# A change to a kernel

A Trainium2 kernel in raw Bass. Each change is traced through the code before it is run; then its result is given, and at the end why.

## The inputs

From the reference program:

~~~python
D_MODEL = 1024
BATCH = 1
SEQ = 2048
DEPTH = 1
CHUNK = 64
N_META = 16
PREFIX_LEN = 128
HEAD_DIM = 64
A_HEADS = 8
A_KV_HEADS = 2
A_GROUP = A_HEADS // A_KV_HEADS
WINDOW = 128
WINDOW_CHUNKS = WINDOW // CHUNK
B_HEADS = 8
Q_BLOCK = 128
D_MIX = (A_HEADS + B_HEADS) * HEAD_DIM
N_BUCKETS = 32
MAX_DISTANCE = 128
N_GROUPS = 4
EXPERTS_PER_GROUP = 8
N_EXPERTS = N_GROUPS * EXPERTS_PER_GROUP
TOP_K_IN_GROUP = 2
D_EXPERT = 512
MOE_BLOCK = 128
LN_EPS = 1e-5
DN_ALPHA = (2 * DEPTH) ** 0.25
DN_BETA = (8 * DEPTH) ** -0.25
N_IN = 2 * A_HEADS * 0 + A_HEADS * HEAD_DIM + 2 * A_KV_HEADS * HEAD_DIM + 3 * B_HEADS * HEAD_DIM + B_HEADS
kernel_name = "hybrid_swa_sink_fox_hmoe_block"
_drawn_inputs = setup_inputs
def setup_inputs(seed: int = 0) -> dict:
    key = jax.random.key(seed)
    ks = jax.random.split(key, 24)
    f32 = jnp.float32
    def nrm(k, shape, scale):
        return jax.random.normal(k, shape, f32) * scale
    return {
        'x': nrm(ks[0], (BATCH, SEQ, D_MODEL), 1.0),
        'meta': nrm(ks[1], (N_META, D_MODEL), 1.0),
        'ln_in_g': 1.0 + nrm(ks[2], (D_MODEL,), 0.02),
        'ln_in_b': nrm(ks[3], (D_MODEL,), 0.02),
        'rel_bias': nrm(ks[4], (N_BUCKETS, A_HEADS), 0.5),
        'w_in': nrm(ks[5], (DEPTH, D_MODEL, N_IN), D_MODEL ** -0.5),
        'b_f': jnp.linspace(1.0, 6.0, B_HEADS, dtype=f32)[None, :] + nrm(ks[6], (DEPTH, B_HEADS), 0.1),
        'sinks': nrm(ks[7], (DEPTH, A_HEADS), 0.5),
        'w_o': nrm(ks[8], (DEPTH, D_MIX, D_MODEL), D_MIX ** -0.5 * DN_BETA),
        'ln1_g': 1.0 + nrm(ks[9], (DEPTH, D_MODEL), 0.02),
        'ln1_b': nrm(ks[10], (DEPTH, D_MODEL), 0.02),
        'w_rg': nrm(ks[11], (DEPTH, D_MODEL, N_GROUPS), D_MODEL ** -0.5),
        'b_rg': nrm(ks[12], (DEPTH, N_GROUPS), 0.01),
        'w_re': nrm(ks[13], (DEPTH, D_MODEL, N_EXPERTS), D_MODEL ** -0.5),
        'b_re': nrm(ks[14], (DEPTH, N_EXPERTS), 0.01),
        'w_e_gate': nrm(ks[15], (DEPTH, N_EXPERTS, D_MODEL, D_EXPERT), D_MODEL ** -0.5),
        'w_e_up': nrm(ks[16], (DEPTH, N_EXPERTS, D_MODEL, D_EXPERT), D_MODEL ** -0.5),
        'w_e_down': nrm(ks[17], (DEPTH, N_EXPERTS, D_EXPERT, D_MODEL), D_EXPERT ** -0.5 * DN_BETA),
        'ln2_g': 1.0 + nrm(ks[18], (DEPTH, D_MODEL), 0.02),
        'ln2_b': nrm(ks[19], (DEPTH, D_MODEL), 0.02),
    }
def setup_inputs(seed=0):
    import zlib
    import numpy as np
    out = dict(_drawn_inputs(seed))
    spreads = {}
    factors = {'meta': 8.022,
     'sinks': 64.0,
     'b_rg': 7.108,
     'b_re': 19.711,
     'ln2_g': 8.469,
     'ln2_b': 8.271}
    for name, (base, spread) in spreads.items():
        noise = np.random.default_rng([zlib.crc32(name.encode()), seed]).standard_normal(out[name].shape)
        drawn = base * np.exp(spread * noise) if base else spread * noise
        out[name] = __import__('jax').numpy.asarray(drawn.astype(out[name].dtype))
    for name, factor in factors.items():
        out[name] = (out[name] * factor).astype(out[name].dtype)
    return out
~~~

## The kernel

This version passes the check below. Parts that the changes do not touch are left out, as marked.

~~~python
import math
from contextlib import ExitStack
import concourse.bass as bass
from concourse import mybir
ALU = mybir.AluOpType
ACT = mybir.ActivationFunctionType
AX = mybir.AxisListType
F32 = mybir.dt.float32
F32R = mybir.dt.float32r
I32 = mybir.dt.int32
U32 = mybir.dt.uint32
P = 128
D = 1024
KT = D // P
# ... lines 15 to 17 left out
TILES = SEQ // P
# ... lines 19 to 29 left out
ALPHA = 2 ** 0.25
N_GROUPS = 4
# ... lines 32 to 34 left out
NEG = -1e30
# ... lines 36 to 48 left out
def wait(engine, sem, value):
    if isinstance(value, int) and value <= 0:
        return
    engine.wait_ge(sem, value)
# ... lines 53 to 57 left out
    def sb(self, name, shape, dt=F32):
        return self.ctx.enter_context(self.nc.sbuf_tensor(f"{self.phase}_{name}", shape, dt))
    def ps(self, name, shape, dt=F32):
        return self.ctx.enter_context(self.nc.psum_tensor(f"{self.phase}_{name}", shape, dt))
    def sem(self, name):
        self.cleared.append(self.nc.alloc_semaphore(name=f"{self.phase}_{name}"))
        return self.cleared[-1]
# ... lines 65 to 81 left out
    tiles, at = {}, 0
    for name, rows, shape in (("k_first", P, (A_KV, WINDOW_FIRST)), ("q_raw", P, (WINDOW_QUERIES, A_HEADS, P)),
                              ("v_cur", P, (WINDOW_VALUES, A_KV, HD + 1)),
                              ("v_prev", META + CHUNK, (WINDOW_VALUES, A_KV, HD + 1)),
                              ("bias", P, (A_HEADS, WINDOW_SPAN)), ("bias0", P, (A_HEADS, WINDOW_SPAN)),
                              ("far", P, (A_HEADS,)), ("sink", P, (A_HEADS,))):
# ... lines 88 to 100 left out
        for half in range(2):
# ... lines 102 to 104 left out
    q_raw, slot = window_tiles(ahead)["q_raw"], n % WINDOW_QUERIES
    for half in range(2):
# ... lines 107 to 110 left out
    tiles, slot = window_tiles(ahead), n % WINDOW_VALUES
    start = max(0, n * P - CHUNK)
    for tile, a, b, first in ((tiles["v_cur"], 0, P, META + n * P), (tiles["v_prev"], 0, META, 0),
                              (tiles["v_prev"], META, META + CHUNK, META + start)):
# ... lines 115 to 121 left out
    for tensor, col, width, rel in ((win["bias"], META, WINDOW_SPAN - META, META - prev), (win["bias0"], 0, META, -META),
                                    (win["bias0"], prev, P, 0)):
# ... lines 124 to 126 left out
def phase_project(nc, sems, ident, t, gates, ahead):
    with ExitStack() as ctx:
# ... lines 129 to 143 left out
        rstd = m.sb("rstd", [P, 2])
# ... lines 145 to 156 left out
        logits = m.sb("logits", [P, 5, B_HEADS])
# ... lines 158 to 163 left out
        ps_hT = m.ps("ps_hT", [P, KT, P])
# ... lines 165 to 214 left out
        for sb in range(SBS):
# ... lines 216 to 246 left out
        def _(sp):
# ... lines 248 to 284 left out
            for sb in range(SBS):
                for i in range(QK):
                    if sb + 1 < SBS and i in NORM_AT:
                        load_x(tile_n(4 * (sb + 1) + NORM_AT[i]))
                    if starts_group(i):
                        G = group_of(sb, i) + 2
# ... lines 291 to 370 left out
        def _(act):
# ... lines 372 to 436 left out
            for sb in range(SBS):
# ... lines 438 to 440 left out
                for i in range(QK):
# ... lines 442 to 455 left out
                    if ends_group(i):
                        G = group_of(sb, i) + 2
# ... lines 458 to 462 left out
        def _(dve):
# ... lines 464 to 534 left out
            for sb in range(SBS):
# ... lines 536 to 541 left out
                for i in range(QK):
                    if sb + 1 < SBS and i in NORM_AT:
                        norm(tile_n(4 * (sb + 1) + NORM_AT[i]))
                    if ends_group(i):
                        G = group_of(sb, i) + 2
# ... lines 547 to 663 left out
    half = N_BUCKETS // 2
# ... lines 665 to 683 left out
    row, first = (A_KV + h) * HD, SBT + META
    for i, cols in enumerate((slice(0, first), slice(first, TOK))):
        for half in range(2):
            sp.dma_start(k_raw[half * HD:half * HD + HD, cols], t["kT"][row:row + HD, cols]).then_inc(ahead["k_in"][i], 16)
    row = (A_HEADS + h) * HD
    for i, cols in enumerate((slice(0, SBT), slice(SBT, SEQ))):
        for half in range(2):
            sp.dma_start(q_raw[half * HD:half * HD + HD, cols], t["qT"][row:row + HD, cols]).then_inc(ahead["q_in"][i], 16)
    cols = slice((A_KV + h) * HD, (A_KV + h + 1) * HD)
    sp.dma_start(v_raw[:, 0:TILES], t["v"][META:TOK, cols].rearrange("(b p) d -> p b d", p=P)).then_inc(ahead["v_in"], 16)
    sp.dma_start(v_raw[0:META, TILES], t["v"][0:META, cols]).then_inc(ahead["v_in"], 16)
def phase_window(nc, sems, ident, t, gates, ahead):
    with ExitStack() as ctx:
# ... lines 697 to 701 left out
        S_BANKS, T_BANKS = 3, 3
# ... lines 703 to 710 left out
        top = m.sb("top", [P, 3, A_HEADS])
# ... lines 712 to 745 left out
        summed = m.sem("summed")
# ... lines 747 to 756 left out
        def is_tile(n):
            return 0 <= n < TILES
# ... lines 759 to 800 left out
            def body(n):
                if n > 0 and is_tile(n + 1):
                    queries_low(n + 1)
                if n < TILES // QUAD - 1:
                    keys_low(n + 1)
                if is_tile(n - 3):
                    store(n - 3)
# ... lines 808 to 844 left out
            def body(n):
                if n < TILES // QUAD - 1:
                    keys_high(n + 1)
                if n == 3:
                    act.wait_ge(dstep, 1)
                    nc.scalar.activation(fa[:], forget[:], ACT.Abs).then_inc(fstep, 1)
                if n == 4:
                    act.wait_ge(fstep, 1)
                    nc.scalar.activation(fa[:], fa[:], ACT.Exp, scale=-1.0).then_inc(fstep, 1)
                if n == 5:
                    act.wait_ge(fstep, 2)
                    nc.scalar.activation(fa[:], fa[:], ACT.Ln, bias=one[:]).then_inc(fstep, 1)
                for half in range(2):
                    if is_tile(n - 1):
                        exponentials(n - 1, half)
                    if half == 0 and is_tile(n - 3):
                        copy_outputs(n - 3, 1)
                    if is_tile(n - 2):
                        copy_turned(n - 2, half)
                if is_tile(n - 1):
                    sink_exponentials(n - 1)
                if is_tile(n + 2):
                    queries_high(n + 2)
                if is_tile(n - 2):
                    copy_outputs(n - 2, 0)
# ... lines 870 to 1001 left out
            def body(n):
                if is_tile(n):
                    scores(n, 0)
                if is_tile(n - 3):
                    values(n - 3, 1)
                if is_tile(n):
                    scores(n, 1)
                    scores(n, 2)
                if is_tile(n - 3):
                    turn_back(n - 3, 0)
                if is_tile(n - 2):
                    turn(n - 2, 0)
                    turn(n - 2, 1)
                if is_tile(n):
                    scores(n, 3)
                if is_tile(n - 3):
                    turn_back(n - 3, 1)
                if is_tile(n - 2):
                    turn(n - 2, 2)
                    values(n - 2, 0)
                    turn(n - 2, 3)
# ... lines 1023 to 1031 left out
    half = keys // 2 // P * P
# ... lines 1033 to 1035 left out
def phase_forget(nc, sems, ident, t, ahead):
    with ExitStack() as ctx:
# ... lines 1038 to 1042 left out
        R_BANKS, T_BANKS = 3, 4
# ... lines 1044 to 1048 left out
        rows, pieces, blocks = [], [], []
# ... lines 1050 to 1106 left out
        summed = m.sem("summed")
# ... lines 1108 to 1229 left out
        def _(act):
# ... lines 1231 to 1247 left out
            def exponential(r):
# ... lines 1249 to 1252 left out
                at = row_at[g][j] + key
                here = s[g % 2][:, at:at + width]
# ... lines 1255 to 1283 left out
        def _(dve):
# ... lines 1285 to 1298 left out
            def maxima(r):
# ... lines 1300 to 1309 left out
                at = row_at[g][j] + key
# ... lines 1311 to 1323 left out
            def divide(n):
# ... lines 1325 to 1333 left out
                nc.vector.tensor_tensor(o[:, n % 2], out[:, :, 0:HD], inv[:, n % 2].unsqueeze(2).to_broadcast([P, 4, HD]),
                                        ALU.mult).then_inc(o_ready, 1)
            nc.vector.tensor_tensor(pair_sum[:], ident[:, 0:HD], ident[:, HD:P], ALU.add).then_inc(cleared, 1)
# ... lines 1337 to 1357 left out
        def _(pe):
# ... lines 1359 to 1364 left out
            def scores(r):
# ... lines 1366 to 1373 left out
                last = key + width == P * (i + 1) + META
# ... lines 1375 to 1380 left out
            def turn(k):
# ... lines 1382 to 1385 left out
                for j in range(skip // P, 4):
                    if b == TILES:
                        pe.wait_ge(probs, pieces_before[n] + sum(len(row_pieces(4 * g + i)) for i in range(j + 1)))
                    at = row_at[g][j] + (0 if b == TILES else META + b * P)
# ... lines 1390 to 1411 left out
            for what, which in steps():
                if what == "block":
                    turn(which)
                    for k in (which - LAG - 1, which - LAG):
                        held = k > 0 and blocks[k][1] == TILES
                        if k >= 0 and held == (k < which - LAG):
# ... lines 1418 to 1420 left out
                elif what == "scores":
                    scores(which)
# ... lines 1423 to 1429 stand in the diff
            "el": m.sb("c_el", [P, count, N_EXPERTS]), "cand": m.sb("c_cand", [P, count, N_EXPERTS]),
            "first": m.sb("c_first", [P, count]), "second": m.sb("c_second", [P, count, N_EXPERTS])}
def choose_group(v, then, logits, left_g, route, s, lo, hi):
    G, E, K = N_GROUPS, PER_GROUP, hi - lo
    gl = logits["g"][:, lo:hi]
    xl = logits["x"][:].rearrange("p (g e) t -> p t g e", g=G)[:, lo:hi]
    top = route["top_group"][:, lo:hi]
    by_group = s["el"][:].rearrange("p t (g e) -> p t g e", g=G)
    then(v.tensor_reduce(top, gl, AX.X, ALU.max))
    then(v.tensor_tensor(s["cand_g"][:], gl, top.unsqueeze(2).to_broadcast([P, K, G]), ALU.is_equal))
    then(v.tensor_tensor(s["cand_g"][:], s["cand_g"][:], left_g[:].unsqueeze(1).to_broadcast([P, K, G]), ALU.mult))
    then(v.tensor_reduce(s["first_g"][:], s["cand_g"][:], AX.X, ALU.max))
    then(v.tensor_tensor(s["group"][:], s["cand_g"][:], s["first_g"][:].unsqueeze(2).to_broadcast([P, K, G]), ALU.is_equal))
# ... lines 1443 to 1461 stand in the diff
    with ExitStack() as ctx:
        m = Space(nc, ctx, "mix", sems)
        NR = N_GROUPS + N_EXPERTS
        gain = m.sb("gain", [P, D])
        shift = m.sb("shift", [P, D])
        w_hi = m.sb("w_hi", [P, KT, D], F32R)
# ... lines 1468 to 1473 stand in the diff
        oT_hi = m.sb("oT_hi", [P, 2, KT, P], F32R)
        oT_lo = m.sb("oT_lo", [P, 2, KT, P], F32R)
        r = m.sb("r", [P, 2, D])
# ... lines 1477 to 1491 stand in the diff
        w_in = ahead["w_in"]
# ... lines 1493 to 1495 left out
        h_in = [m.sem(f"h_in{i}") for i in range(2)]
# ... lines 1497 to 1499 left out
        mixed = m.sem("mixed")
        summed = m.sem("summed")
# ... lines 1502 to 1506 left out
        h1_ready = m.sem("h1_ready")
# ... lines 1508 to 1516 stand in the diff
        chosen = choose_tensors(m, MIXED_EARLY)
        left_ready = m.sem("left_ready")
        chose = m.sem("chose")
        block = ctx.enter_context(nc.Block())
        def tiles(engine, body):
            body(0, 0, 0)
            body(1, 1, 0)
            with engine.Fori(1, TILES // 2 - 1) as pair:
                body(2 * pair, 0, pair)
                body(2 * pair + 1, 1, pair)
            body(TILES - 2, 0, TILES // 2 - 1)
            body(TILES - 1, 1, TILES // 2 - 1)
        def is_tile(n, *numbers):
            return isinstance(n, int) and n in numbers
        def before(n, slot, use):
            return n - 1, 1 - slot, use if slot else use - 1
# ... lines 1533 to 1535 left out
        def _(sp):
            def load_o(n, slot):
# ... lines 1538 to 1544 stand in the diff
                    load_o(n, slot)
                if not is_tile(n, 0):
# ... lines 1547 to 1549 left out
            sp.dma_start(gain[:], row_broadcast(t["ln1_g"][0], P)).then_inc(norm_in, 16)
            sp.dma_start(shift[:], row_broadcast(t["ln1_b"][0], P)).then_inc(norm_in, 16)
            sp.dma_start(w_router[:, :, 0:N_GROUPS], t["w_rg"][0].rearrange("(k p) n -> p k n", p=P)).then_inc(router_in, 16)
# ... lines 1553 to 1558 stand in the diff
            nc.gpsimd.memset(eps[:], EPS).then_inc(eps_ready, 1)
            nc.gpsimd.iota(left_g[:], [[-1, N_GROUPS]], base=N_GROUPS, channel_multiplier=0,
# ... lines 1561 to 1566 stand in the diff
                pool.wait_ge(h1_scaled, n + 1)
                pool.dma_start(t["h1"][bass.ds(n * P, P), :], h1[:, slot]).then_inc(h1_stored[slot], 16)
                pool.dma_start(t["acc"][bass.ds(n * P, P), :], scaled_h1[:, slot]).then_inc(acc_stored[slot], 16)
# ... lines 1570 to 1573 left out
        @block.scalar
# ... lines 1575 to 1585 stand in the diff
                nc.scalar.activation(junk[:], r[:, slot], ACT.Square, bias=nm,
# ... lines 1587 to 1590 left out
            def scale_h1(n, slot, use):
# ... lines 1592 to 1601 stand in the diff
                    turned_high(0, 0, 0)
                act.wait_ge(w_in[k], 16)
                nc.scalar.activation(w_hi[:, k], w_piece(ahead, k), ACT.Copy).then_inc(w_high, 1)
# ... lines 1605 to 1616 stand in the diff
        def _(dve):
# ... lines 1618 to 1633 stand in the diff
                dve.wait_ge(scaled, n + 1)
# ... lines 1635 to 1654 stand in the diff
                instruction.then_inc(chose, 1)
                dve.wait_ge(chose, steps[0])
# ... lines 1657 to 1674 stand in the diff
            def turn_o(n, slot, use):
                pe.wait_ge(o_in[slot], 16 * (use + 1))
                wait(pe, oT_split, n)
                for k in range(KT):
                    done = nc.tensor.transpose(ps_oT[:, k], o[slot][:, k * P:(k + 1) * P], ident[:])
                done.then_inc(o_turned, 1)
            def products(slot, c, k):
                out, cols = ps_mix[:, c * 512:(c + 1) * 512], slice(c * 512, (c + 1) * 512)
                nc.tensor.matmul(out, oT_hi[:, slot, k], w_hi[:, k, cols], start=k == 0, stop=False)
                nc.tensor.matmul(out, oT_hi[:, slot, k], w_lo[:, k, cols], start=False, stop=False)
                return nc.tensor.matmul(out, oT_lo[:, slot, k], w_hi[:, k, cols], start=False, stop=k == KT - 1)
# ... lines 1686 to 1732 stand in the diff
DT = D_EXPERT // P
NOBODY = 4 * SEQ
LEAST_PAIRS = 2 * SEQ // P // 2
def phase_route(nc, sems, ident, t, logits, route, fetch):
    with ExitStack() as ctx:
        m = Space(nc, ctx, "route", sems)
        T, G, E, X = TILES, N_GROUPS, PER_GROUP, N_EXPERTS
        left_g = m.sb("left_g", [P, G])
        left_x = m.sb("left_x", [P, X])
        before = m.sb("before", [P, P])
        ones = m.sb("ones", [P, P])
        block_no = m.sb("block_no", [ROWS, 1])
        chosen = choose_tensors(m, T - MIXED_EARLY)
# ... lines 1746 to 1748 left out
        cand = m.sb("cand", [P, T, X])
        second = m.sb("second", [P, T, X])
        pick = [route["first_pick"], second]
        top = route["top"]
# ... lines 1753 to 1796 left out
        def _(sp):
            sp.wait_ge(listed, 1)
            first = sp.value_load(route["expert"][0:1, 0:1], min_val=0, max_val=N_EXPERTS - 1)
            for part in range(4):
                ks = slice(part * KT // 4, (part + 1) * KT // 4)
                for j, name in enumerate(("w_e_gate", "w_e_up")):
                    src = t[name][0, bass.ds(first, 1)].squeeze(0).rearrange("(k p) n -> p k n", p=P)
                    sp.dma_start(fetch["w_raw"][:, ks, j], src[:, ks]).then_inc(fetch["gu_in"][part], 16)
            for half in range(2):
                ks = slice(half * DT // 2, (half + 1) * DT // 2)
                src = t["w_e_down"][0, bass.ds(first, 1)].squeeze(0).rearrange("(k p) n -> p k n", p=P)
                sp.dma_start(fetch["d_raw"][:, ks], src[:, ks]).then_inc(fetch["dn_in"][half], 16)
# ... lines 1809 to 1843 left out
        def _(dve):
            steps = [0]
            def then(instruction):
                steps[0] += 1
                instruction.then_inc(step, 1)
                dve.wait_ge(step, steps[0])
            v = nc.vector
            gl = logits["g"]
            def row(ap, n):
# ... lines 1853 to 1859 stand in the diff
            v.tensor_tensor(den[:], top[1][:], top[0][:], ALU.subtract).then_inc(to_exp, 1)
            v.tensor_tensor(gcand[:], gl[:], route["top_group"][:].unsqueeze(2).to_broadcast([P, T, G]),
                            ALU.subtract).then_inc(to_exp, 1)
            then(v.tensor_tensor(second[:], logits["x"][:].rearrange("p x t -> p t x"), route["first_pick"][:], ALU.subtract))
# ... lines 1864 to 1869 left out
            v.tensor_reduce(expert_of[:], passed[:], AX.X, ALU.add).then_inc(numbered, 1)
# ... lines 1871 to 1899 left out
            for part in range(4):
# ... lines 1901 to 1910 left out
                v.tensor_tensor(carried[:, cols, 0], at_block[:, cols], spread(code, ROWS), ALU.mult).then_inc(carried_ready, 1)
# ... lines 1912 to 1921 left out
        def _(pe):
            pe.wait_ge(consts, 14)
            pe.wait_ge(both_ready, 1)
            nc.tensor.matmul(ps_count[:, 0:X], ones[:], sofar[:, :, T - 1], start=True, stop=True).then_inc(counted, 1)
# ... lines 1926 to 1929 left out
            nc.tensor.transpose(ps_expert[0:1, 0:ROWS], expert_of[:], ident[0:ROWS, 0:ROWS]).then_inc(expert_turned, 1)
# ... lines 1931 to 1936 left out
def phase_experts(nc, sems, ident, t, route, fetch):
    with ExitStack() as ctx:
# ... lines 1939 to 2002 left out
        def before(b, slot, use):
            return b - 1, 1 - slot, use if slot else use - 1
# ... lines 2005 to 2007 left out
        def _(sp):
# ... lines 2009 to 2011 left out
            def fetch_gate_up(b):
                expert, fresh = look_up(b)
                for part in range(4):
                    ks = slice(part * KT // 4, (part + 1) * KT // 4)
# ... lines 2016 to 2019 left out
            def fetch_down(b):
                expert, fresh = look_up(b)
                wait(sp, dn_split, DT * b)
                for half in range(2):
                    ks = slice(half * DT // 2, (half + 1) * DT // 2)
# ... lines 2025 to 2027 left out
            def body(b, slot, use):
                if not is_block(b, 0):
                    fetch_down(b)
                fetch_gate_up(b + 2)
# ... lines 2032 to 2060 left out
            def body(b, slot, use):
                gather(b + 2, slot, use + 1)
                if not (is_block(b, 0) or is_block(b, 1)):
                    scatter(b - 2, slot, use - 1)
# ... lines 2065 to 2110 left out
            def body(b, slot, use):
                if not is_block(b, 0):
                    if not is_block(b, 1):
                        output(b - 2, slot, use - 1)
                    hidden_high(b - 1)
                    dn_highs(b - 1)
                gu_highs(b + 1, range(0, EARLY))
                swish(b)
                x_high(b + 1, 1 - slot)
                gu_highs(b + 1, range(EARLY, KT))
# ... lines 2121 to 2159 left out
            def body(b, slot, use):
                pick_index(b + 2, slot, use + 1)
                if not is_block(b, 0):
                    hidden_low(b - 1)
                    dn_lows(b - 1)
                    pick_code(*before(b, slot, use))
                gu_lows(b + 1, range(0, EARLY))
                swish(b)
                x_low(b + 1, 1 - slot)
                gu_lows(b + 1, range(EARLY, KT))
# ... lines 2170 to 2216 left out
            def body(b, slot, use):
                gate_up(b, slot)
                turn_x(*after(b, slot, use))
                if not is_block(b, 0):
                    down(b - 1)
                turn_hidden(b)
# ... lines 2223 to 2237 left out
        rstd = m.sb("rstd", [P, 4])
# ... lines 2239 to 2276 left out
            def body(n, slot, use):
                nm = nmean[:, slot:slot + 1]
                act.wait_ge(base_in[slot], 16 * (use + 1))
                wait(act, ready, n - 3)
                nc.scalar.activation(junk[:], base[:, slot], ACT.Copy, scale=-1.0 / D, accum_out=nm).then_inc(averaged, 1)
                act.wait_ge(averaged, n + 1)
                nc.scalar.activation(junk[:], base[:, slot], ACT.Square, bias=nm,
                                     accum_out=ssq[:, slot:slot + 1]).then_inc(squared, 1)
                act.wait_ge(squared, n + 1)
                nc.scalar.activation(std[:, slot:slot + 1], ssq[:, slot:slot + 1], ACT.Sqrt, scale=1.0 / D,
                                     bias=eps[:]).then_inc(rooted, 1)
# ... lines 2288 to 2291 left out
            def body(n, slot, use):
                dve.wait_ge(rooted, n + 1)
                nc.vector.reciprocal(rstd[:, slot:slot + 1], std[:, slot:slot + 1]).then_inc(scaled, 1)
                wait(dve, stored[slot], 16 * use)
                nc.vector.scalar_tensor_tensor(out=out[:, slot], in0=base[:, slot], scalar=nmean[:, slot:slot + 1],
                                               in1=gain[:], op0=ALU.add, op1=ALU.mult).then_inc(normed, 1)
                dve.wait_ge(scaled, n + 1)
                dve.wait_ge(normed, n + 1)
                nc.vector.scalar_tensor_tensor(out=out[:, slot], in0=out[:, slot], scalar=rstd[:, slot:slot + 1],
                                               in1=shift[:], op0=ALU.mult, op1=ALU.add).then_inc(ready, 1)
# ... lines 2302 to 2309 left out
        ident = ctx.enter_context(nc.sbuf_tensor("ident", [P, P], F32))
        keep = Space(nc, ctx, "keep", ctx)
        logits = {"g": keep.sb("group_logits", [P, TILES, N_GROUPS]), "x": keep.sb("expert_logits", [P, N_EXPERTS, TILES])}
        route = {"gate": [keep.sb(f"gate{i}", [P, TILES]) for i in range(2)],
                 "top_group": keep.sb("top_group", [P, TILES]),
                 "top": [keep.sb(f"top{i}", [P, TILES]) for i in range(2)],
                 "first_pick": keep.sb("first_pick", [P, TILES, N_EXPERTS]),
                 "codes": keep.sb("codes", [P, ROWS + 2]),
                 "gates": keep.sb("gates", [P, ROWS + 2]),
# ... lines 2319 to 2371 left out
~~~

## The check

Each version is built for the chip and then run in the instruction-level simulator with its race detector on. The run must end, and the outputs must be finite and agree with the reference within bounds. A version can fail by a data race, a semaphore race, a deadlock, NaN or inf, wrong values, a read of memory that it has not written, or a refusal by the build. The simulator fills memory that was never written with NaN and refuses most reads of bytes that still belong to an earlier tile. The race detector takes semaphore waits and drains, with what follows from them, as order. Queue order serves between TensorE's matmuls and transposes, except in the row-tile case below; on another engine it does not order a compute instruction's write after an earlier compute instruction's read, whatever the distance. It also counts as data races, when nothing orders them, two engines on one PSUM bank and 32-partition quadrant, reads included; two matmuls from different row tiles of one tiling mode into one bank and quadrant; and two Pool instructions in which different Q7 cores both read or both write the same 16 partitions, the cores being counted from each operand's start partition. A wait on an engine's compute instruction covers its earlier compute instructions. Most reads of SBUF or PSUM bytes last written under another tensor's name are refused, padding included.

## Change 1, to the kernel above

~~~diff
--- before.py
+++ after.py
@@ -1423,7 +1423,7 @@
             for k in range(len(blocks) - LAG, len(blocks)):
                 values(k)
             turn_back(UNITS - 1)
-MIXED_EARLY = TILES - 3
+MIXED_EARLY = TILES - 4
 def choose_tensors(m, count):
     return {"cand_g": m.sb("c_cand_g", [P, count, N_GROUPS]), "first_g": m.sb("c_first_g", [P, count]),
             "group": m.sb("c_group", [P, count, N_GROUPS]), "hide": m.sb("c_hide", [P, count, N_GROUPS]),
@@ -1443,19 +1443,19 @@
     then(v.tensor_scalar(s["hide"][:], s["group"][:], 1.0, -NEG, ALU.subtract, ALU.mult))
     then(v.tensor_tensor(by_group, xl, s["group"][:].unsqueeze(3).to_broadcast([P, K, G, E]), ALU.mult))
     then(v.tensor_tensor(by_group, by_group, s["hide"][:].unsqueeze(3).to_broadcast([P, K, G, E]), ALU.add))
-def choose_experts(v, then, logits, left_x, route, s, lo, hi):
+def choose_expert(v, then, left_x, route, s, lo, hi, i):
     X, K = N_EXPERTS, hi - lo
     el, cand, first = s["el"], s["cand"], s["first"]
-    for i in range(2):
-        top = route["top"][i][:, lo:hi]
-        pick = route["first_pick"][:, lo:hi] if i == 0 else s["second"][:]
-        then(v.tensor_reduce(top, el[:], AX.X, ALU.max))
-        then(v.tensor_tensor(cand[:], el[:], top.unsqueeze(2).to_broadcast([P, K, X]), ALU.is_equal))
-        then(v.tensor_tensor(cand[:], cand[:], left_x[:].unsqueeze(1).to_broadcast([P, K, X]), ALU.mult))
-        then(v.tensor_reduce(first[:], cand[:], AX.X, ALU.max))
-        then(v.tensor_tensor(pick, cand[:], first[:].unsqueeze(2).to_broadcast([P, K, X]), ALU.is_equal))
-        if i == 0:
-            then(v.scalar_tensor_tensor(out=el[:], in0=pick, scalar=10 * NEG, in1=el[:], op0=ALU.mult, op1=ALU.add))
+    top = route["top"][i][:, lo:hi]
+    pick = route["first_pick"][:, lo:hi] if i == 0 else s["second"][:]
+    then(v.tensor_reduce(top, el[:], AX.X, ALU.max))
+    then(v.tensor_tensor(cand[:], el[:], top.unsqueeze(2).to_broadcast([P, K, X]), ALU.is_equal))
+    then(v.tensor_tensor(cand[:], cand[:], left_x[:].unsqueeze(1).to_broadcast([P, K, X]), ALU.mult))
+    then(v.tensor_reduce(first[:], cand[:], AX.X, ALU.max))
+    then(v.tensor_tensor(pick, cand[:], first[:].unsqueeze(2).to_broadcast([P, K, X]), ALU.is_equal))
+    if i == 0:
+        then(v.scalar_tensor_tensor(out=el[:], in0=pick, scalar=10 * NEG, in1=el[:], op0=ALU.mult, op1=ALU.add))
+def mark_chosen(v, then, logits, route, s, lo, hi):
     both = logits["x"][:].rearrange("p x t -> p t x")[:, lo:hi]
     then(v.tensor_tensor(both, route["first_pick"][:, lo:hi], s["second"][:], ALU.add))
 def phase_mix(nc, sems, ident, t, logits, route, ahead):
@@ -1468,6 +1468,16 @@
         w_lo = m.sb("w_lo", [P, KT, D], F32R)
         w_router = m.sb("w_router", [P, KT, NR])
         b_router = m.sb("b_router", [P, NR])
+        gain_col = m.sb("gain_col", [P, KT])
+        shift_col = m.sb("shift_col", [P, KT])
+        weighted = m.sb("weighted", [P, KT, 2, NR])
+        even = m.sb("even", [P, P])
+        means = m.sb("means", [P, 2, NR])
+        centred = m.sb("centred", [P, KT, NR])
+        w_two = m.sb("w_two", [P, KT, 2, NR], F32R)
+        fold = m.sb("fold", [2 * NR, NR])
+        both = m.sb("both", [2 * NR, 2 * P])
+        held = m.sb("held", [P, 2])
         eps = m.sb("eps", [P, 1])
         o = [ahead["o_first"], m.sb("o_second", [P, D])]
         h = m.sb("h", [P, 2, D])
@@ -1477,15 +1487,17 @@
         h1 = m.sb("h1", [P, 2, D])
         scaled_h1 = m.sb("scaled_h1", [P, 2, D])
         junk = m.sb("junk", [P, D])
-        h1T = m.sb("h1T", [P, KT, P])
+        rT_hi = m.sb("rT_hi", [P, KT, 2 * P], F32R)
+        rT_lo = m.sb("rT_lo", [P, KT, 2 * P], F32R)
         nmean = m.sb("nmean", [P, 2])
         ssq = m.sb("ssq", [P, 2])
         std = m.sb("std", [P, 2])
         rstd = m.sb("rstd", [P, 2])
         ps_oT = m.ps("ps_oT", [P, KT, P])
         ps_mix = m.ps("ps_mix", [P, D])
-        ps_hT = m.ps("ps_hT", [P, KT, P])
+        ps_rT = m.ps("ps_rT", [P, KT, P])
         ps_router = m.ps("ps_router", [P, 512])
+        ps_back = m.ps("ps_back", [P, 512])
         norm_in = m.sem("norm_in")
         router_in = m.sem("router_in")
         eps_ready = m.sem("eps_ready")
@@ -1508,9 +1520,18 @@
         h1_stored = [m.pool_dma_sem(f"h1_stored{i}") for i in range(2)]
         h1_scaled = m.sem("h1_scaled")
         acc_stored = [m.pool_dma_sem(f"acc_stored{i}") for i in range(2)]
-        h1_turned = m.sem("h1_turned")
-        h1T_ready = m.sem("h1T_ready")
+        r_turned = m.sem("r_turned")
+        rT_high = m.sem("rT_high")
+        rT_split = m.sem("rT_split")
+        router_made = m.sem("router_made")
+        averages = m.sem("averages")
+        averages_out = m.sem("averages_out")
+        w_two_high = m.sem("w_two_high")
+        fold_ready = m.sem("fold_ready")
         routed = m.sem("routed")
+        routed_out = m.sem("routed_out")
+        routed_back = m.sem("routed_back")
+        kept = m.sem("kept")
         logits_ready = m.sem("logits_ready")
         left_g = m.sb("left_g", [P, N_GROUPS])
         left_x = m.sb("left_x", [P, N_EXPERTS])
@@ -1538,7 +1559,7 @@
                 wait(sp, o_turned, n - 1)
                 sp.dma_start(o[slot][:], t["o"][bass.ds(n * P, P), :]).then_inc(o_in[slot], 16)
             def load_h(n, slot):
-                wait(sp, summed, n - 1)
+                wait(sp, summed, 2 * n - 2)
                 sp.dma_start(h[:, slot], t["h"][bass.ds(n * P, P), :]).then_inc(h_in[slot], 16)
             def load(n, slot, use):
                 if not is_tile(n, 0, 1):
@@ -1553,6 +1574,9 @@
             sp.dma_start(w_router[:, :, N_GROUPS:], t["w_re"][0].rearrange("(k p) n -> p k n", p=P)).then_inc(router_in, 16)
             sp.dma_start(b_router[:, 0:N_GROUPS], row_broadcast(t["b_rg"][0], P)).then_inc(router_in, 16)
             sp.dma_start(b_router[:, N_GROUPS:], row_broadcast(t["b_re"][0], P)).then_inc(router_in, 16)
+            with nc.allow_non_contiguous_dma(reason="two rows by columns"):
+                sp.dma_start(gain_col[:], t["ln1_g"][0].rearrange("(k p) -> p k", p=P)).then_inc(router_in, 16)
+                sp.dma_start(shift_col[:], t["ln1_b"][0].rearrange("(k p) -> p k", p=P)).then_inc(router_in, 16)
             tiles(sp, load)
         @block.gpsimd
         def _(pool):
@@ -1561,6 +1585,17 @@
                            allow_small_or_imprecise_dtypes=True).then_inc(left_ready, 1)
             nc.gpsimd.iota(left_x[:], [[-1, N_EXPERTS]], base=N_EXPERTS, channel_multiplier=0,
                            allow_small_or_imprecise_dtypes=True).then_inc(left_ready, 1)
+            nc.gpsimd.memset(even[:], 1.0 / D).then_inc(router_made, 1)
+            pool.wait_ge(router_in, 96)
+            for i, col in enumerate((gain_col, shift_col)):
+                nc.gpsimd.tensor_tensor(weighted[:, :, i], w_router[:], col[:].unsqueeze(2).to_broadcast([P, KT, NR]),
+                                        ALU.mult).then_inc(router_made, 1)
+            pool.wait_ge(averages_out, 1)
+            nc.gpsimd.tensor_tensor(centred[:], weighted[:, :, 0], means[:, 0].unsqueeze(1).to_broadcast([P, KT, NR]),
+                                    ALU.subtract).then_inc(router_made, 1)
+            pool.wait_ge(w_two_high, 1)
+            nc.gpsimd.tensor_tensor(w_two[:, :, 1], centred[:], w_two[:, :, 0].bitcast(F32), ALU.subtract
+                                    ).then_inc(router_made, 1)
             def store(n, slot, use):
                 if is_tile(n, TILES - 2, TILES - 1):
                     nc.gpsimd.drain()
@@ -1575,11 +1610,11 @@
         def _(act):
             def turned_high(n, slot, use):
                 act.wait_ge(o_turned, n + 1)
-                wait(act, mixed, n - 1)
+                wait(act, mixed, 2 * n - 2)
                 nc.scalar.activation(oT_hi[:, slot], ps_oT[:], ACT.Copy).then_inc(oT_high, 1)
             def norm(n, slot, use):
                 nm = nmean[:, slot:slot + 1]
-                act.wait_ge(summed, n + 1)
+                act.wait_ge(summed, 2 * n + 2)
                 wait(act, h1_ready, n - 1)
                 nc.scalar.activation(junk[:], r[:, slot], ACT.Copy, scale=-1.0 / D, accum_out=nm).then_inc(averaged, 1)
                 act.wait_ge(averaged, n + 1)
@@ -1592,10 +1627,25 @@
                 act.wait_ge(h1_ready, n + 1)
                 wait(act, acc_stored[slot], 16 * use)
                 nc.scalar.activation(scaled_h1[:, slot], h1[:, slot], ACT.Copy, scale=ALPHA).then_inc(h1_scaled, 1)
-            def copy_h1T(n, slot, use):
-                act.wait_ge(h1_turned, n + 1)
-                wait(act, routed, n)
-                nc.scalar.activation(h1T[:], ps_hT[:], ACT.Copy).then_inc(h1T_ready, 1)
+            def turned_back_high(n, slot, use):
+                act.wait_ge(r_turned, n + 1)
+                wait(act, routed, use)
+                nc.scalar.activation(rT_hi[:, :, slot * P:(slot + 1) * P], ps_rT[:], ACT.Copy).then_inc(rT_high, 1)
+            def last_turned_back_high(n, slot, use):
+                act.wait_ge(r_turned, n + 1)
+                for half in range(2):
+                    ks = slice(half * KT // 2, (half + 1) * KT // 2)
+                    nc.scalar.activation(rT_hi[:, ks, slot * P:(slot + 1) * P], ps_rT[:, ks], ACT.Copy).then_inc(rT_high, 1)
+            def copy_routed(pair):
+                act.wait_ge(routed, pair + 1)
+                wait(act, routed_back, pair)
+                nc.scalar.activation(both[:], ps_router[0:2 * NR, 0:2 * P], ACT.Copy).then_inc(routed_out, 1)
+            def copy_averages():
+                act.wait_ge(averages, 1)
+                nc.scalar.activation(means[:].rearrange("p i n -> p (i n)"), ps_back[:, 0:2 * NR], ACT.Copy).then_inc(averages_out, 1)
+            def router_high():
+                act.wait_ge(router_made, 4)
+                nc.scalar.activation(w_two[:, :, 0], centred[:], ACT.Copy).then_inc(w_two_high, 1)
             act.wait_ge(eps_ready, 1)
             for k in range(KT):
                 if k == 2:
@@ -1605,12 +1655,19 @@
             def body(n, slot, use):
                 if not is_tile(n, TILES - 1):
                     turned_high(*after(n, slot, use))
+                if not is_tile(n, 0):
+                    scale_h1(*before(n, slot, use))
+                if is_tile(n, 0):
+                    copy_averages()
+                    router_high()
+                elif slot == 1 and not is_tile(n, 1):
+                    copy_routed(use - 1)
+                if not is_tile(n, 0):
+                    turned_back_high(*before(n, slot, use))
+                if is_tile(n, TILES - 1):
+                    last_turned_back_high(n, slot, use)
                 norm(n, slot, use)
-                if not is_tile(n, 0):
-                    copy_h1T(*before(n, slot, use))
-                    scale_h1(*before(n, slot, use))
                 if is_tile(n, TILES - 1):
-                    copy_h1T(n, slot, use)
                     scale_h1(n, slot, use)
             tiles(act, body)
         @block.vector
@@ -1618,16 +1675,30 @@
             def turned_low(n, slot, use):
                 dve.wait_ge(oT_high, n + 1)
                 nc.vector.tensor_tensor(oT_lo[:, slot], ps_oT[:], oT_hi[:, slot].bitcast(F32), ALU.subtract).then_inc(oT_split, 1)
-            def residual(n, slot, use):
-                dve.wait_ge(h_in[slot], 16 * (use + 1))
-                dve.wait_ge(mixed, n + 1)
-                nc.vector.scalar_tensor_tensor(out=r[:, slot], in0=h[:, slot], scalar=ALPHA, in1=ps_mix[:],
+            def residual(n, slot, use, half):
+                cols = slice(half * 512, (half + 1) * 512)
+                if half == 0:
+                    dve.wait_ge(h_in[slot], 16 * (use + 1))
+                    wait(dve, r_turned, n - 1)
+                dve.wait_ge(mixed, 2 * n + half + 1)
+                nc.vector.scalar_tensor_tensor(out=r[:, slot, cols], in0=h[:, slot, cols], scalar=ALPHA, in1=ps_mix[:, cols],
                                                op0=ALU.mult, op1=ALU.add).then_inc(summed, 1)
+            def turned_back_low(n, slot, use):
+                dve.wait_ge(rT_high, n + 1)
+                here = slice(slot * P, (slot + 1) * P)
+                nc.vector.tensor_tensor(rT_lo[:, :, here], ps_rT[:], rT_hi[:, :, here].bitcast(F32), ALU.subtract
+                                        ).then_inc(rT_split, 1)
+            def last_turned_back_low(n, slot, use):
+                here = slice(slot * P, (slot + 1) * P)
+                for half in range(2):
+                    ks = slice(half * KT // 2, (half + 1) * KT // 2)
+                    dve.wait_ge(rT_high, n + 1 + half)
+                    nc.vector.tensor_tensor(rT_lo[:, ks, here], ps_rT[:, ks], rT_hi[:, ks, here].bitcast(F32), ALU.subtract
+                                            ).then_inc(rT_split, 1)
             def norm(n, slot, use):
                 dve.wait_ge(rooted, n + 1)
                 nc.vector.reciprocal(rstd[:, slot:slot + 1], std[:, slot:slot + 1]).then_inc(scaled, 1)
                 wait(dve, h1_stored[slot], 16 * use)
-                wait(dve, h1_turned, n - 1)
                 wait(dve, h1_scaled, n - 1)
                 nc.vector.scalar_tensor_tensor(out=h1[:, slot], in0=r[:, slot], scalar=nmean[:, slot:slot + 1],
                                                in1=gain[:], op0=ALU.add, op1=ALU.mult).then_inc(normed, 1)
@@ -1635,20 +1706,32 @@
                 dve.wait_ge(normed, n + 1)
                 nc.vector.scalar_tensor_tensor(out=h1[:, slot], in0=h1[:, slot], scalar=rstd[:, slot:slot + 1],
                                                in1=shift[:], op0=ALU.mult, op1=ALU.add).then_inc(h1_ready, 1)
-            def keep_logits(n, slot, use):
-                dve.wait_ge(routed, n + 1)
-                nc.vector.tensor_tensor(logits["g"][:, bass.ds(n, 1), :].squeeze(1), ps_router[:, 0:N_GROUPS],
-                                        b_router[:, 0:N_GROUPS], ALU.add)
-                nc.vector.tensor_tensor(logits["x"][:, :, bass.ds(n, 1)].squeeze(2), ps_router[:, N_GROUPS:NR],
-                                        b_router[:, N_GROUPS:NR], ALU.add).then_inc(logits_ready, 1)
+            def hold_scales(pair):
+                wait(dve, logits_ready, pair)
+                nc.vector.tensor_copy(held[:], rstd[:]).then_inc(kept, 1)
+            def keep_logits(pair):
+                dve.wait_ge(routed_back, pair + 1)
+                dve.wait_ge(kept, pair + 1)
+                for j in range(2):
+                    here = bass.ds(2 * pair + j, 1)
+                    at = j * NR
+                    nc.vector.scalar_tensor_tensor(out=logits["g"][:, here, :].squeeze(1), in0=ps_back[:, at:at + N_GROUPS],
+                                                   scalar=held[:, j:j + 1], in1=b_router[:, 0:N_GROUPS],
+                                                   op0=ALU.mult, op1=ALU.add)
+                    done = nc.vector.scalar_tensor_tensor(out=logits["x"][:, :, here].squeeze(2),
+                                                          in0=ps_back[:, at + N_GROUPS:at + NR],
+                                                          scalar=held[:, j:j + 1], in1=b_router[:, N_GROUPS:NR],
+                                                          op0=ALU.mult, op1=ALU.add)
+                done.then_inc(logits_ready, 1)
             for k in range(KT):
                 if k == 2:
                     turned_low(0, 0, 0)
                 dve.wait_ge(w_high, k + 1)
                 nc.vector.tensor_tensor(w_lo[:, k], w_piece(ahead, k), w_hi[:, k].bitcast(F32), ALU.subtract).then_inc(w_split, 1)
             dve.wait_ge(norm_in, 32)
-            dve.wait_ge(router_in, 64)
+            dve.wait_ge(router_in, 96)
             dve.wait_ge(left_ready, 2)
+            nc.vector.tensor_tensor(fold[:], ident[0:2 * NR, 0:NR], ident[0:2 * NR, NR:2 * NR], ALU.add).then_inc(fold_ready, 1)
             steps = [0]
             def then(instruction):
                 steps[0] += 1
@@ -1657,18 +1740,32 @@
             def body(n, slot, use):
                 if not is_tile(n, TILES - 1):
                     turned_low(*after(n, slot, use))
-                if not is_tile(n, 0, 1):
-                    keep_logits(*before(*before(n, slot, use)))
+                if is_tile(n, TILES - 1):
+                    choose_expert(nc.vector, then, left_x, route, chosen, 0, MIXED_EARLY, 1)
+                residual(n, slot, use, 0)
+                if slot == 0 and not is_tile(n, 0):
+                    hold_scales(use - 1)
+                if not is_tile(n, 0):
+                    turned_back_low(*before(n, slot, use))
+                if slot == 1 and not is_tile(n, 1):
+                    keep_logits(use - 1)
+                residual(n, slot, use, 1)
+                if is_tile(n, 0):
+                    dve.wait_ge(averages_out, 1)
+                    nc.vector.scalar_tensor_tensor(out=b_router[:], in0=means[:, 1], scalar=float(D), in1=b_router[:],
+                                                   op0=ALU.mult, op1=ALU.add).then_inc(fold_ready, 1)
+                if is_tile(n, TILES - 3):
+                    dve.wait_ge(logits_ready, MIXED_EARLY // 2)
+                    choose_group(nc.vector, then, logits, left_g, route, chosen, 0, MIXED_EARLY)
                 if is_tile(n, TILES - 2):
-                    dve.wait_ge(logits_ready, MIXED_EARLY)
-                    choose_group(nc.vector, then, logits, left_g, route, chosen, 0, MIXED_EARLY)
+                    choose_expert(nc.vector, then, left_x, route, chosen, 0, MIXED_EARLY, 0)
                 if is_tile(n, TILES - 1):
-                    choose_experts(nc.vector, then, logits, left_x, route, chosen, 0, MIXED_EARLY)
-                residual(n, slot, use)
+                    mark_chosen(nc.vector, then, logits, route, chosen, 0, MIXED_EARLY)
+                    last_turned_back_low(n, slot, use)
                 norm(n, slot, use)
                 if is_tile(n, TILES - 1):
-                    keep_logits(*before(n, slot, use))
-                    keep_logits(n, slot, use)
+                    hold_scales(use)
+                    keep_logits(use)
             tiles(dve, body)
         @block.tensor
         def _(pe):
@@ -1686,47 +1783,73 @@
             def mix(n, slot, c):
                 if c == 0:
                     pe.wait_ge(oT_split, n + 1)
-                    wait(pe, summed, n)
+                wait(pe, summed, 2 * n - 1 + c)
                 for k in range(KT):
                     done = products(slot, c, k)
-                if c == D // 512 - 1:
-                    done.then_inc(mixed, 1)
+                done.then_inc(mixed, 1)
             def mix_first(slot):
                 pe.wait_ge(oT_split, 1)
                 for k in range(KT):
                     pe.wait_ge(w_split, k + 1)
                     for c in range(D // 512):
                         done = products(slot, c, k)
-                done.then_inc(mixed, 1)
-            def turn_h1(n, slot, use):
-                pe.wait_ge(h1_ready, n + 1)
-                wait(pe, h1T_ready, n)
+                        if k == KT - 1:
+                            done.then_inc(mixed, 1)
+            def router_averages():
+                pe.wait_ge(router_made, 3)
                 for k in range(KT):
-                    done = nc.tensor.transpose(ps_hT[:, k], h1[:, slot, k * P:(k + 1) * P], ident[:])
-                done.then_inc(h1_turned, 1)
-            def router(n):
-                pe.wait_ge(h1T_ready, n + 1)
-                wait(pe, logits_ready, n)
+                    done = nc.tensor.matmul(ps_back[:, 0:2 * NR], even[:], weighted[:, k].rearrange("p i n -> p (i n)"),
+                                            start=k == 0, stop=k == KT - 1)
+                done.then_inc(averages, 1)
+            def turn_r(n, slot, use):
+                wait(pe, rT_split, n)
                 for k in range(KT):
-                    done = nc.tensor.matmul(ps_router[:, 0:NR], h1T[:, k], w_router[:, k], start=k == 0, stop=k == KT - 1)
+                    if k % (KT // 2) == 0:
+                        pe.wait_ge(summed, 2 * n + 1 + k // (KT // 2))
+                    done = nc.tensor.transpose(ps_rT[:, k], r[:, slot, k * P:(k + 1) * P], ident[:])
+                done.then_inc(r_turned, 1)
+            def router(pair, last=False):
+                pe.wait_ge(rT_split, 2 * pair + 2)
+                wait(pe, routed_out, pair)
+                for k in range(KT):
+                    if last and k == KT // 2:
+                        pe.wait_ge(rT_split, TILES + 1)
+                    if k == KT - 1:
+                        nc.tensor.matmul(ps_router[0:NR, 0:2 * P], w_two[:, k, 0], rT_lo[:, k], start=False, stop=False)
+                    done = nc.tensor.matmul(ps_router[0:2 * NR, 0:2 * P], w_two[:, k].rearrange("p i n -> p (i n)"),
+                                            rT_hi[:, k], start=k == 0, stop=k == KT - 1)
+                    if k < KT - 1:
+                        nc.tensor.matmul(ps_router[0:NR, 0:2 * P], w_two[:, k, 0], rT_lo[:, k], start=False, stop=False)
                 done.then_inc(routed, 1)
+            def route_back(pair):
+                pe.wait_ge(routed_out, pair + 1)
+                wait(pe, logits_ready, pair)
+                for j in range(2):
+                    done = nc.tensor.matmul(ps_back[:, j * NR:(j + 1) * NR], both[:, j * P:(j + 1) * P], fold[:],
+                                            start=True, stop=True)
+                done.then_inc(routed_back, 1)
             def body(n, slot, use):
                 if not is_tile(n, 0, TILES - 1):
                     turn_o(*after(n, slot, use))
                 if is_tile(n, 0):
                     mix_first(slot)
                     turn_o(*after(n, slot, use))
-                    pe.wait_ge(router_in, 64)
+                    router_averages()
                 else:
                     mix(n, slot, 0)
-                    if not is_tile(n, 1):
-                        router(n - 2)
+                    if is_tile(n, 1):
+                        pe.wait_ge(router_made, 5)
+                        pe.wait_ge(fold_ready, 2)
+                    elif slot == 1:
+                        router(use - 1)
+                    turn_r(*before(n, slot, use))
+                    if slot == 1 and not is_tile(n, 1):
+                        route_back(use - 1)
                     mix(n, slot, 1)
-                    turn_h1(*before(n, slot, use))
                 if is_tile(n, TILES - 1):
-                    router(n - 1)
-                    turn_h1(n, slot, use)
-                    router(n)
+                    turn_r(n, slot, use)
+                    router(use, True)
+                    route_back(use)
             turn_o(0, 0, 0)
             tiles(pe, body)
 ROWS = 64
@@ -1853,7 +1976,9 @@
                 return ap.unsqueeze(1).to_broadcast([P, T, n])
             dve.wait_ge(consts, 2)
             choose_group(v, then, logits, left_g, route, chosen, MIXED_EARLY, T)
-            choose_experts(v, then, logits, left_x, route, chosen, MIXED_EARLY, T)
+            for i in range(2):
+                choose_expert(v, then, left_x, route, chosen, MIXED_EARLY, T, i)
+            mark_chosen(v, then, logits, route, chosen, MIXED_EARLY, T)
             dve.wait_ge(consts, 14)
             v.tensor_tensor_scan(sofar[:].rearrange("p x t -> p (x t)"), same[:].rearrange("p x t -> p (x t)"),
                                  logits["x"][:].rearrange("p x t -> p (x t)"), 0.0, ALU.mult, ALU.add).then_inc(both_ready, 1)
~~~

### Trace

1. The diff, in order.
- `MIXED_EARLY` goes from TILES-3 (13) to TILES-4 (12).
- `choose_experts` splits into `choose_expert(..., i)` and `mark_chosen`.
- phase_mix gains `gain_col`, `shift_col`, `weighted`, `even`, `means`, `centred`, `w_two`, `fold`, `both`, `held`; `h1T` gives way to `rT_hi`/`rT_lo`; PSUM `ps_hT` becomes `ps_rT`, and `ps_back` is added.
- Semaphores `r_turned`, `rT_high`, `rT_split`, `router_made`, `averages`, `routed_out`, `routed_back`, `kept` and others are added.
- sp: `load_h` waits 2n-2, and two column DMAs raise `router_in` to 96.
- Pool builds the weighted router.
- ACT: new copies, reordered body.
- DVE: halved residual, `held`, new `keep_logits`, and choice steps spread over tiles TILES-3, TILES-2, TILES-1.
- PE: `mixed` twice per tile, turning of `r`, router by pairs, `route_back`.
- phase_route calls the split helpers.

2. Algebra. Do the new logits equal the old? `centred` = gw minus its mean over D, so r·centred = (r - mean r)·gw. `held` multiplies by rstd, and `means[:, 1]` times D is the sum of shift·w, added to `b_router`. `fold` [72, 36] stacks two identities, so `route_back` adds the w_hi and w_lo rows. The values agree.

3. PSUM space and flags. Banks: ps_oT 2, ps_mix 2, ps_rT 2, ps_router 1, ps_back 1, total 8, which fits. In `router`, k=0 starts on `ps_router[0:72, 0:256]`, which sets the bits of quadrants 0 to 2. The 36-row matmul has start=False and adds on rows 0 to 35, leaving rows 36 to 63 untouched. One group per bank is open. Operand shapes [128,72] by [128,256] are legal, and the output is 1 KiB. The Trainium skill's PSUM page gives one bank per matmul, and this stays inside it. SBUF grows by about 19 KiB; the `ahead` tensors are not all printed, so the total cannot be formed.

4. Pool set-up. `router_made` counts memset 1, products 3, `centred` 4, `w_two` low 5. PE waits 3, ACT waits 4, PE waits 5. Does Pool read its own `weighted` safely? `pool.wait_ge(averages_out, 1)` follows ACT's wait on `averages`, which follows PE's `router_made` 3. `centred` closes likewise through `w_two_high`. Six DMAs give 96, and both waiters ask for 96.

5. `mixed` and `summed`. Tile n ends at 2n+2 on both. `mix` c=0 waits 2n-1 (half 0 of n-1 read) and c=1 waits 2n. `turned_high(n)` waits mixed 2n-2, so tile n-2 is done with its slot. `residual` half 0 waits `r_turned` n-1, hence r's slot has been turned. Its ACT readers are covered by the `rooted` wait of tile n-2, and its DVE reader by the `normed` wait. Halves sit in separate banks, so PE on bank 1 beside DVE on bank 0 does not collide.

6. `rT` and `ps_rT`. `turn_r(n)` waits `rT_split` n. DVE reads after ACT, by `rT_high`. `turned_back_high` waits `routed` use, freeing the old pair. On the last tile, rT_high goes 15, 16, 17; DVE's half 0 waits 16 and reads bank 0 while ACT reads bank 1. `router(7, True)` waits rT_split 16, then TILES+1 = 17. These counts match.

7. `both`, `ps_back`, `held`. `copy_routed(p)` waits routed_back p; `route_back(p)` waits logits_ready p; `hold_scales(p)` waits logits_ready p. Can `norm(n)` overwrite `rstd` while `held` is being copied? The copy precedes `residual(n, slot, use, 1)`, whose `summed` 2n+2 ACT awaits before `rooted`, which DVE awaits. That chain orders it. In body 2 the copy takes tiles 0 and 1, the right pair.

8. Deadlock, by body 3. PE: turn_o(4), mix 0, router(0) needs rT_split 2 from DVE body 2, turn_r(2), route_back(0) needs ACT's copy_routed(0). ACT reaches it after turned_high(4) and scale_h1(2), both satisfied. DVE: residual(3,0) needs mixed 7, turned_back_low(2) needs rT_high 3, then keep_logits(0). No cycle appears. Body 0: PE's `router_averages` needs only Pool, and ACT's `router_high` needs Pool after `averages_out`. This moves too.

9. The choice steps. logits_ready counts pairs: after keep_logits(5) it is 6, and MIXED_EARLY // 2 = 6. keep_logits(5) falls in n=13 = TILES-3, where the guard `if is_tile(n, TILES - 3):` should emit `choose_group`. Is that guard ever true? `tiles` emits body(0), body(1), then `with engine.Fori(1, TILES // 2 - 1) as pair`, i.e. pairs 1 to 6, n = 2 to 13, then body(14) and body(15) with Python ints. Pair 7 is peeled, so the loop ends at pair 6 and n=13 is its `2 * pair + 1`.

10. In that loop n is an expression of a loop variable, and `is_tile` returns `isinstance(n, int) and n in numbers`. So it is False at n=13, and no other body has the int 13. The hunks do not alter `tiles`. `choose_group` is therefore not emitted in phase_mix at all, nor is its wait on `logits_ready`. The former guard was TILES-2, which is peeled; that is what moved.

11. Who else writes `chosen["el"]`? `choose_group` writes it through `by_group = s["el"]...`. `choose_expert` writes `el` only at the end of i=0, after reading it. At n=14, `choose_expert(..., 0)` is emitted and its first instruction is `v.tensor_reduce(top, el[:], AX.X, ALU.max)`, reading [P, 12, 32] of `mix_c_el`, which nothing has written under that name. Those bytes are either unwritten or last written under an earlier phase's tensor. `route["top_group"][:, 0:12]` is also left unwritten, for phase_route's subtraction to read later.

12. Anything earlier? Bodies 0 to 13 close by steps 4 to 8, and the n=14 `then` chain blocks on nothing outstanding. The phase_route split keeps the old order for i in 0, 1 over tiles 12 to 15, with `chosen` sized 4, and comes after the failing read.

13. Weighing. The semaphore scheme and arithmetic hold. The certain fault, on every schedule, is the missing `choose_group`: DVE's read of `el` in tile 14. If the read were tolerated, NaN or wrong picks would follow; the refused read comes first. The forecast is a read of memory not written.

Verdict before the run: it reads memory that it has not written, or goes out of bounds (chance of passing: 3 in 100).

### Result

The version read memory that it had not written, or went out of bounds.

~~~text
RuntimeError: Attempt to read data for sbuf tensor mix_c_el (id: 126) accessed memory that's potentially conflicting with
  - fox_p_lo (line 59, 
~~~

## Trying a fix

Steps 9 to 11 found it: `mix_c_el`, refused against `fox_p_lo` (message cut there), is `chosen["el"]`. A repair needs `choose_group` in peeled tile 14. Separately, `copy_routed` runs only for pairs 0 to 6, while `route_back(7)` waits for `routed_out` 8; pair 7 needs a copy.

~~~diff
--- before.py
+++ after.py
@@ -1669,4 +1669,5 @@
                 norm(n, slot, use)
                 if is_tile(n, TILES - 1):
+                    copy_routed(use)
                     scale_h1(n, slot, use)
             tiles(act, body)
@@ -1755,5 +1756,5 @@
                     nc.vector.scalar_tensor_tensor(out=b_router[:], in0=means[:, 1], scalar=float(D), in1=b_router[:],
                                                    op0=ALU.mult, op1=ALU.add).then_inc(fold_ready, 1)
-                if is_tile(n, TILES - 3):
+                if is_tile(n, TILES - 2):
                     dve.wait_ge(logits_ready, MIXED_EARLY // 2)
                     choose_group(nc.vector, then, logits, left_g, route, chosen, 0, MIXED_EARLY)
~~~

`choose_group` now precedes the first read of `el`, and its wait for `logits_ready` 6 is met by `keep_logits(5)` in tile 13. `copy_routed(7)` waits for `routed` 8 and `routed_back` 7; both come before DVE's last `norm`, so no cycle forms, and `routed_out` reaches 8. No space is added. What remains is the risk of an error in the new router that the first fault hid. Chance of passing: 84 in 100.

The patched version passed the check.

The run confirms the two hunks together, not each alone; the patched version was not run on a chip. They cure both faults. The spread gives up a tile: `choose_group` moves from 13 to 14. For the first fault alone, the loop bounds in `tiles` are another place to mend. "both come before DVE's last `norm`" is false for `routed` 8: that `norm` does not wait for it. No cycle forms because the last that `router(7, True)` needs of DVE is `rT_split` 17, raised before that `norm`.

## Why change 1 failed

The deciding rules are `isinstance(n, int)` in `is_tile`, which drops a guarded call at any tile inside `Fori`, and the check's refusal of bytes last written under another tensor's name. Before the change the guard asked for `TILES - 2`, a peeled tile, so the call was emitted ahead of its readers.

A chip would be harmed too: by the code, the experts of tiles 0 to 11 would be picked from stale bytes, and `top_group` stays unwritten there (not run).

The rule behind the second fault is the semaphore count: a wait for at least a count is met only if the increments that run add up to that count. Before the change `keep_logits` read `ps_router` itself after its wait for `routed`, with no ACT copy between; the change put `copy_routed` on that path and emitted none for the last pair. With the first fault alone mended, PE would hang (not run).

The trace in hindsight. The forecast was right. Steps 9 to 11 decided it. Step 13 is false: "The semaphore scheme and arithmetic hold." `copy_routed` runs at n = 3, 5, ..., 15, seven times, one short of what `route_back(7)` needs. The same step's "If the read were tolerated, NaN or wrong picks would follow" leaves out that the kernel would then hang and never end. Step 8 only followed the start, "by body 3", and step 7 gave the pair waits without counting the last pair, so the missing copy went unseen. The result settles the read of `el` and that it comes first; the failing run does not reach the hang, and the patched version lacks it.

To carry over. When a guard for a Python-int tile number is moved to another tile, check that this tile is peeled out of the dynamic loop; and for work done one pair late, count the increments of the last pair against its waits.
